# A change to a kernel

A Trainium2 kernel in raw Bass for eight cores. Each change is traced through the code before it is run; then its result is given, and at the end why.

## The inputs

From the reference program:

~~~python
D_MODEL = 1024
BATCH = 8
SEQ = 2048
DEPTH = 2
DEC_BATCH = 128
DEC_SEQ = 4
PAST_LEN = 16384
D_PLE = 256
EPS = 1e-6
A_GROUPS = 4
D_A = D_MODEL // 2
A_CH = D_A // A_GROUPS
CHUNK = 128
D_B = D_MODEL // 2
CONV_W = 3
C_GROUPS = 4
D_C = D_MODEL // 2
C_CH = D_C // C_GROUPS
POOL_WINDOWS = (2, 4, 8, 16)
MAX_WIN = 16
N_BRANCH = 3
SPLITS = (D_A, 2 * D_A, 2 * D_A + D_B, 2 * D_A + 2 * D_B, 2 * D_A + 3 * D_B, 2 * D_A + 3 * D_B + D_C)
D_IN_TOTAL = 2 * D_A + 3 * D_B + D_C + N_BRANCH * D_MODEL
D_FF = 2816
def setup_inputs(seed: int = 0) -> dict:
    key = jax.random.key(seed)
    ks = iter(jax.random.split(key, 48))
    def nrm(shape, scale):
        return jax.random.normal(next(ks), shape, jnp.float32) * scale
    def gain(shape):
        return 1.0 + nrm(shape, 0.05)
    L = DEPTH
    return {
        'x_prompt': nrm((BATCH, SEQ, D_MODEL), 1.0),
        'x_sample': nrm((DEC_BATCH, DEC_SEQ, D_MODEL), 1.0),
        'state_conv': nrm((L, DEC_BATCH, CONV_W - 1, D_B), 1.0),
        'state_pool': nrm((L, DEC_BATCH, MAX_WIN - 1, D_C), 1.0),
        'p_prompt': nrm((L, BATCH, SEQ, D_PLE), 1.0),
        'p_sample': nrm((L, DEC_BATCH, DEC_SEQ, D_PLE), 1.0),
        'g_ffn1': gain((L, D_MODEL)),
        'w_ffn1_up': nrm((L, D_MODEL, 2 * D_FF), D_MODEL ** -0.5),
        'w_ffn1_down': nrm((L, D_FF, D_MODEL), D_FF ** -0.5),
        'g_mix': gain((L, D_MODEL)),
        'w_in': nrm((L, D_MODEL, D_IN_TOTAL), D_MODEL ** -0.5),
        'a_ln_g': gain((L, D_A)),
        'a_ln_b': nrm((L, D_A), 0.02),
        'a_ws': nrm((L, A_GROUPS, CHUNK, CHUNK), 0.5 * CHUNK ** -0.5),
        'a_bs': 1.0 + nrm((L, A_GROUPS, CHUNK), 0.1),
        'a_out': nrm((L, D_A, D_MODEL), D_A ** -0.5),
        'b_conv': nrm((L, CONV_W, D_B), CONV_W ** -0.5),
        'b_out': nrm((L, D_B, D_MODEL), D_B ** -0.5),
        'c_w': nrm((L, C_GROUPS, C_CH, C_CH), C_CH ** -0.5),
        'c_scale': 1.0 + nrm((L, D_C), 0.1),
        'c_out': nrm((L, D_C, D_MODEL), D_C ** -0.5),
        'w_o': nrm((L, D_MODEL, D_MODEL), D_MODEL ** -0.5),
        'g_ffn2': gain((L, D_MODEL)),
        'w_ffn2_up': nrm((L, D_MODEL, 2 * D_FF), D_MODEL ** -0.5),
        'w_ffn2_down': nrm((L, D_FF, D_MODEL), D_FF ** -0.5),
        'g_ple': gain((L, D_MODEL)),
        'w_ple_gate': nrm((L, D_MODEL, D_MODEL), D_MODEL ** -0.5),
        'w_ple_proj': nrm((L, D_PLE, D_MODEL), D_PLE ** -0.5),
        'g_final': gain((D_MODEL,)),
    }
~~~

## The kernel

This version passes the check below. Parts that the changes do not touch are left out, as marked.

~~~python
import numpy as np
from contextlib import ExitStack
import concourse.bass as bass
import concourse.mybir as mybir
from concourse.bass_utils import run_bass_kernel_spmd
F32 = mybir.dt.float32
BF16 = mybir.dt.bfloat16
AF = mybir.ActivationFunctionType
ALU = mybir.AluOpType
L = 2
D = 1024
DFF = 2816
NF = DFF // 128
DIN = 6144
EPS = 1e-6
NUNIT = 20
UNIT = 1024
NTA = 3
NV = 56
TT = 1088
HEAD = 4
TAIL = 3
LAGS = {"down": (0, 1), "wo": (0, 2), "ple": (1, 3)}
APPLIES = {"down": 8, "wo": 2, "ple": 2, "up": 4, "u": 8, "xc": 8}
G_FFN1, G_MIX, G_FFN2, G_PLE, C_SCALE, B_CONV, LN_G, LN_B = 0, 8, 16, 24, 32, 36, 48, 52
MERGED = [4, 5, 6, 7, 16, 17, 18, 19]
BRANCHES = (1, 2, 0)
BRANCH_ROW = (0, 8, 12)
RSTDX_ENDS = [(4, 8), (8, 9)]
GROUPS = [[(0, 512), (512, 512)], [(0, 384), (384, 384), (768, 320)]]
PARTS = [[[("p", 0, 512)]] * 2, [[("p", 0, 384)]] * 2 + [[("p", 0, 256), ("s", 256, 64)]]]
BLOCKS = [[[0, 1, 2, 3], [4, 5, 6, 7]], [[0, 1, 2], [3, 4, 5], [6, 7, 8]]]
NBLK = [8, 9]
def group_of(t, i):
    return next(g for g, b in enumerate(BLOCKS[t]) if i in b)
def block(i):
    return i * 128, (64 if i == 8 else 128)
class Tally:
    def __init__(self):
        self.sems, self.value, self.after, self.make = {}, {}, {}, None
    def restart(self):
        self.value = {}
    def sem(self, name):
        if name not in self.sems:
            self.sems[name] = self.make(name)
        return self.sems[name]
    def tick(self, name, *key, by=1):
        self.value[name] = self.value.get(name, 0) + by
        self.after[name, key] = self.value[name]
        return self.sem(name), by
    def land(self, name, *key):
        return self.tick(name, *key, by=16)
    def done(self, name, *key):
        return self.sem(name), self.after.get((name, key), 1)
class Ring:
    def __init__(self):
        self.turn, self.held, self.at = 0, {}, {}
    def take(self, among, key, freed_by):
        i = among[self.turn % len(among)]
        self.turn += 1
        self.at[key] = (i, self.held.get(i))
        self.held[i] = freed_by
class CountingWalk:
    def matmul(self, *a, **k):
        return self
# ... lines 66 to 68 left out
    def __init__(self, e):
        self.e, self.seen = e, {}
    def wait_ge(self, sem, n):
        if self.seen.get(sem.num, 0) < n:
            self.seen[sem.num] = n
            self.e.wait_ge(sem, n)
def build_nc():
    nc = bass.Bass("TRN2", target_bir_lowering=False)
    def din(name, shape):
        return nc.dram_tensor(name, list(shape), F32, kind="ExternalInput").ap()
    def dout(name, shape):
        return nc.dram_tensor(name, list(shape), F32, kind="ExternalOutput").ap()
    x_d = din("xT", [8, 128, 2112])
# ... lines 82 to 97 left out
    T = Tally()
    tick, land, done = T.tick, T.land, T.done
    banks_ring, ringA, ringB, ringX, ringR, ringS, ringQ = (Ring() for _ in range(7))
    bank_at, tmpA_at, tmpB_at, xcb_at, rstd_at, stat_at, sq0_at = (r.at for r in (banks_ring, ringA, ringB, ringX, ringR, ringS, ringQ))
    ringX.held[0] = ("bd_cast",)
    slabs, unit_of, sent = {}, {}, []
    def plan_slabs(t, l):
        def ffn(w):
            for f in range(NF):
                slabs["up", t, l, w, f] = [(w_up[w][l, o, f], 8, 128) for o in range(2)]
            for d in range(8):
                slabs["down", t, l, w, d] = [(w_dn[w][l, d, :, a * 128:b * 128], b - a, 128) for a, b in ((0, 8), (8, 16), (16, NF))]
# ... lines 110 to 137 left out
    def send():
        while len(sent) < len(parts):
            n = len(sent)
            if n >= NUNIT and parts[n - NUNIT][0] not in last_use:
                return
            sent.append(parts[n])
            steps.append(("load", parts[n], last_use[parts[n - NUNIT][0]] if n >= NUNIT else None))
    def free_slab(key, event):
        last_use[key] = event
        send()
    def schedule():
        squares, sums, applies, late, jobs = [], [], [], [], []
        age = [0]
        def add(*step):
            steps.append(step)
        def item(*step):
            steps.append(step)
            age[0] += 1
            while squares and squares[0][0] <= age[0]:
                add("sq", *squares.pop(0)[1])
            while sums and sums[0][0] <= age[0]:
                stat()
            rate = APPLIES.get(step[0], 0)
            if step[0] == "ple" and applies and step[1] == 1 and applies[0][1] % 2:
                rate = 1
            if step[0] == "up" and not applies:
                for _ in range(min(len(late), 2)):
                    apply(late)
                    if not late:
                        for c in range(8):
# ... lines 168 to 171 left out
                for job in jobs.pop(0):
                    run_job(*job)
        def stat():
            t, n, d, g = sums.pop(0)[1]
            while any(entry[1] == (t, n, d, g) for entry in squares):
                add("sq", *squares.pop(0)[1])
            if (t, n, g) not in stat_at:
                ringS.take((6,) if (t, n) == (0, 8) else (6, 7), (t, n, g), ("ln", t, n, g))
            add("stat", t, n, d, g)
            if d == 7:
                scale(t, n, g)
        def scale(t, n, g):
            ringR.take((4 + g,) if (t, n) == (0, 8) else range(4), (t, n, g), ("apply", t, n, g, 7))
            add("rstd", t, n, g)
            for c in range(8):
                (late if (t, n) == (0, 8) else applies).append((t, n, g, c))
        def apply(queue):
            t, n, g, c = queue.pop(0)
            add("apply", t, n, g, c)
            if n == 8 and c % 2:
                add("yout", t, g, c // 2)
        def need(t, n, g):
            while any(entry[1][:2] == (t, n) and entry[1][3] == g for entry in sums):
                stat()
            while (t, n, g, 7) in applies:
                apply(applies)
            assert (t, n, g) in rstd_at
        def after_x(kind, t, n, d, g):
            sq_lag, sum_lag = LAGS[kind]
            if kind == "down" and g == len(GROUPS[t]) - 1:
                sum_lag = 2
            sums.append((age[0] + sum_lag, (t, n, d, g)))
            if n % 2 and d == 0:
                if g < 2:
                    ringB.take([g], ("sumsq", t, n, g), ("sqadd", t, n, 7, g))
                else:
                    ringX.take([0], ("sumsq", t, n, g), ("sqadd", t, n, 7, g))
            elif n % 2:
                ringA.take(range(NTA), ("sqf", t, n, d, g), ("sqadd", t, n, d, g))
            if sq_lag:
                squares.append((age[0] + sq_lag, (t, n, d, g)))
            else:
                add("sq", t, n, d, g)
        def bank(key, freed_by):
            banks_ring.take(free_banks, key, freed_by)
        def run_job(what, *k):
            if what == "sq0":
                ringQ.take(range(4), k, ("stat0",) + k)
                if k[2] == 0:
                    ringS.take((7,) if k[0] else (6, 7), (k[0], 0, k[1]), ("ln", k[0], 0, k[1]))
                add("sq0", *k)
            elif what == "rstd0":
                scale(k[0], 0, k[1])
            elif what == "biases":
                bank(("wsum", 0), ("biasmat", 0))
                bank(("wsum", 1), ("biasmat", 1))
                bank(("bdsum",), ("biassmat",))
                add("biases")
            else:
                add(what, *k)
        def first_norm(what, t, g, *chunks):
            return [(what, t, g, c) for c in chunks]
        add("setup")
        for q in range(4):
            add("xload", 0, q)
        add("vecs")
# ... lines 238 to 253 left out
        for t in range(2):
            G = GROUPS[t]
            ng = len(G)
            grp = range(ng)
            def ffn(l, w, t=t, ng=ng, grp=grp):
                n = 4 * l + 2 * w
                def up(f, g):
                    k = (t, l, w, f, g)
                    bank(("up_g",) + k, ("silu",) + k)
                    bank(("up_u",) + k, ("act",) + k)
                    ringA.take(range(NTA), ("silu",) + k, ("act",) + k)
                    need(t, n, g)
                    item("up", *k)
# ... lines 267 to 274 left out
                        add("state_in", l)
                    for g in grp:
                        up(f, g)
                    free_slab(("up", t, l, w, f), ("up_u", t, l, w, f, ng - 1))
                if w == 0:
                    add("pload", t, l)
                def down(d, g):
                    k = (t, l, w, d, g)
                    bank(("down",) + k, ("res",) + k)
                    item("down", *k)
                    after_x("down", t, n + 1, d, g)
                for d in range(8 - TAIL):
                    for g in grp:
# ... lines 288 to 296 left out
                def pc():
                    k = pcs_due.pop(0)
                    bank(("pc",) + k, ("pcs",) + k)
                    add("pc", *k)
# ... lines 301 to 326 left out
                def sgate():
                    k = sg_due.pop(0)
                    bank(("sg",) + k, ("sgb",) + k)
                    ringB.take(range(2), ("sgb",) + k, ("sgmul",) + k)
                    add("sgate", *k)
# ... lines 332 to 379 left out
                        after_x("wo", t, 4 * l + 2, d, g)
                        if g == ng - 1:
                            free_slab(("wo", t, l, d), ("wo", t, l, d, g))
            def ple(l, t=t, ng=ng, grp=grp):
                for g in grp:
                    need(t, 4 * l + 3, g)
                    for d in range(8):
                        k = (t, l, d, g)
                        bank(("pg",) + k, ("psig",) + k)
                        bank(("pp",) + k, ("pmul",) + k)
                        ringA.take(range(NTA), ("psig",) + k, ("pmul",) + k)
                        ringB.take(range(2), ("pmul",) + k, ("padd",) + k)
                        item("ple", *k)
                        after_x("ple", t, 4 * l + 4, d, g)
                        if g == ng - 1:
                            free_slab(("pg", t, l, d), ("pg",) + k)
                            if d % 4 == 3:
                                free_slab(("pp", t, l, d // 4), ("pp",) + k)
            for l in range(L):
                ffn(l, 0)
                mixer(l)
                ffn(l, 1)
                if l == L - 1:
                    assert not jobs
                    if t == 0:
                        for c in range(8):
                            add("xstage", c)
                        jobs += [[], [], first_norm("sq0", 1, 0, 0)]
                        jobs += [first_norm("stat0", 1, 0, c - 1) + first_norm("sq0", 1, 0, c) for c in range(1, 8)]
                        jobs += [first_norm("stat0", 1, 0, 7) + [("rstd0", 1, 0)]]
                        for g in (1, 2):
                            jobs += [first_norm("sq0", 1, g, 0, 1)]
                            jobs += [first_norm("stat0", 1, g, c - 2, c - 1) + first_norm("sq0", 1, g, c, c + 1) for c in (2, 4, 6)]
                            jobs += [first_norm("stat0", 1, g, 6, 7) + [("rstd0", 1, g)]]
                ple(l)
        while sums:
            stat()
        while applies:
            apply(applies)
    schedule()
    assert len(sent) == len(parts)
    with ExitStack() as es:
        def sb(name, shape, dt=F32):
            return es.enter_context(nc.sbuf_tensor("sb_" + name, list(shape), dt))
        xT = sb("xT", [128, 8, TT])
        hT = sb("hT", [128, 8, TT], BF16)
        R = sb("R", [128, 22, TT], BF16)
# ... lines 427 to 430 left out
        rstd = [sb(f"rstd{i}", [128, 512]) for i in range(6)]
        cinp = sb("cinp", [128, 2 + 1024])
        cins = sb("cins", [128, 4, 96])
        xcb = [sb(f"xcb{i}", [128, 15 + 512]) for i in range(3)]
        xcs = sb("xcs", [128, 4, 304])
# ... lines 436 to 440 left out
        ones_bf = sb("ones_bf", [128, 128], BF16)
# ... lines 442 to 450 left out
        banks = [es.enter_context(nc.psum_tensor(f"bank{i}", [128, 512], F32)) for i in range(8)]
        T.make = lambda name: es.enter_context(nc.semaphore("s_" + name))
# ... lines 453 to 457 left out
        def slab_views(key):
            return [units[unit_of[key, q]][:, 0:kc * c].rearrange("p (k c) -> p k c", c=c) for q, (_, kc, c) in enumerate(slabs[key])]
        def part_in(key, q):
            return done(f"unit{unit_of[key, q]}", key, q)
        def v_block(i):
            return R[:64, 20, 0:512] if i == 8 else v_rows[:, i * 512:(i + 1) * 512]
        def vcol(l, off, c):
            o = l * NV + off + c
            return vec_sb[:, o:o + 1]
        def gain_col(n, c):
            if n == 8:
                return vec_sb[:, L * NV + c:L * NV + c + 1]
            return vcol(n // 4, (G_FFN1, G_MIX, G_FFN2, G_PLE)[n % 4], c)
        def cols(t, g):
            c0, n = GROUPS[t][g]
            return c0, n, slice(c0, c0 + n)
        def stat_bank(t, nn, g):
            return banks[stat_at[t, nn, g][0]]
        def x_rows(c):
            return R[:, 4 + 2 * c:6 + 2 * c, :].rearrange("p a t -> p (a t)").bitcast(F32)
        def x_of(t, nn, c, cs):
            return x_rows(c)[:, cs] if (t, nn) == (1, 0) else xT[:, c, cs]
        def sq0_rows(key, n):
            o = sq0_at[key][0] * 512
            return R[:, 20:22, :].rearrange("p a t -> p (a t)")[:, o:o + n]
        def square(t, g, d):
            c0, n = GROUPS[t][g]
            if t:
                return R[:, d, c0:c0 + n]
            if g == 0:
                return R[:, d // 2, (d % 2) * 512:(d % 2) * 512 + 512]
            rows = (cinp[:, :] if d < 4 else xcs[:, :, :].rearrange("p a t -> p (a t)")).bitcast(BF16)
            return rows[:, (d % 4) * 512:(d % 4) * 512 + 512]
        def sum_rows(t, nn, g):
            if g < 2:
                i, freed = tmpB_at["sumsq", t, nn, g]
                return tmpB[i], freed
            i, freed = xcb_at["sumsq", t, nn, g]
            return xcb[i], freed
        def sqf_rows(*key):
            i, freed = tmpA_at[("sqf",) + key]
            return tmpA[i], freed
        def conv_runs(t, l, j, g):
            c0 = GROUPS[t][g][0]
            return [(cinp, 2 + c0 + o, 1, o, m) if what == "p" else (cins[:, j, :], 32, 16, o, m) for what, o, m in PARTS[t][g]]
        def tensor_program(e):
            w = Waits(e)
            def take(*key):
                b, freed = bank_at[key]
                if freed:
                    w.wait_ge(*done(*freed))
                return banks[b]
            def chain(out, pairs, each=None):
                last = None
                for i, (lt, rh) in enumerate(pairs):
                    if each:
                        w.wait_ge(*done(*each(i)))
                    last = e.matmul(out, lt, rh, start=(i == 0), stop=(i == len(pairs) - 1))
                return last
            def weights(*key):
                for q in range(len(slabs[key])):
                    w.wait_ge(*part_in(key, q))
                return slab_views(key)
            def take_stat(t, nn, g):
                freed = stat_at[t, nn, g][1]
                if freed:
                    w.wait_ge(*done(*freed))
                return stat_bank(t, nn, g)
            def from_h(t, nn, g, b, wt, cs, m):
                pairs = [(wt[:, kk, 0:m], hT[:, kk, cs]) for kk in range(8)]
                return chain(b, pairs, lambda kk: ("apply", t, nn, g, kk))
            for st in steps:
                kind, k = st[0], st[1:]
                if kind == "stat0":
                    t, g, c = k
                    n = cols(t, g)[1]
                    w.wait_ge(*done("consts"))
                    w.wait_ge(*done("sq0", *k))
                    e.matmul(take_stat(t, 0, g)[:, :n], ones_bf[:], sq0_rows(k, n), start=(c == 0), stop=(c == 7)).then_inc(*tick("stat0", *k))
                elif kind == "biases":
                    w.wait_ge(*done("bd_cast"))
                    for l in range(L):
                        b = take("wsum", l)
                        e.matmul(b[:, :], ones_bf[:], wsT_b[:, 4 * l:4 * l + 4, :], start=True, stop=True).then_inc(*tick("wsum", l))
                    b = take("bdsum")
                    e.matmul(b[:, :], ones_bf[0:64, :], bd_b[:, :, :], start=True, stop=True).then_inc(*tick("bdsum"))
                elif kind == "stat":
                    t, nn, d, g = k
                    c0, n, cs = cols(t, g)
                    if nn % 2:
                        if d == 7:
                            w.wait_ge(*done("sqadd", t, nn, d, g))
                            e.matmul(take_stat(t, nn, g)[:, :n], ones_bf[:], hT[:, 7, cs], start=True, stop=True).then_inc(*tick("stat", t, nn, g))
                        continue
                    w.wait_ge(*done("sq", t, nn, d, g))
                    src = square(t, g, d) if nn == 8 else (R if nn % 4 == 0 else hT)[:, d, cs]
                    last = e.matmul(take_stat(t, nn, g)[:, :n], ones_bf[:], src, start=(d == 0), stop=(d == 7))
                    if d == 7:
                        last.then_inc(*tick("stat", t, nn, g))
                elif kind == "up":
                    t, l, wh, f, g = k
# ... lines 559 to 563 left out
                    b = take("up_u", *k)
                    from_h(t, nn, g, b[:, :n], wu, cs, 128).then_inc(*tick("up_u", *k))
                elif kind == "down":
                    t, l, wh, d, g = k
# ... lines 568 to 578 left out
                elif kind == "v":
# ... lines 580 to 582 left out
                    b = take("v", *k)
                    chain(b[:m, :], [(hT[:, kk, t0:t0 + m], wv[kk // 2][:, kk % 2, :]) for kk in range(8)]).then_inc(*tick("v", *k))
                elif kind == "conv":
                    t, l, j, g = k
                    c0, n, cs = cols(t, g)
                    for wt, what in zip(weights("conv", t, l, j), ("cg", "xb", "bg")):
                        b = take(what, *k)
                        from_h(t, 4 * l + 1, g, b[:, :n], wt, cs, 128).then_inc(*tick(what, *k))
                elif kind == "pc":
                    t, l, j, g = k
# ... lines 593 to 595 left out
                    b = take("pc", *k)
                    e.matmul(b[:, :n], cw_b[:, l, j, :], R[:, 16 + j, cs], start=True, stop=True).then_inc(*tick("pc", *k))
                elif kind == "sgate":
                    t, l, j, g = k
# ... lines 600 to 639 left out
        def scalar_program(e):
            w = Waits(e)
            def tmpA_for(*key):
                i, freed = tmpA_at[key]
                if freed:
                    w.wait_ge(*done(*freed))
                return tmpA[i]
            def bank_of(*key):
                w.wait_ge(*done(*key))
                return banks[bank_at[key][0]]
            for st in steps:
                kind, k = st[0], st[1:]
                if kind == "sq0":
                    t, g, c = k
                    c0, n, cs = cols(t, g)
                    freed = sq0_at[k][1]
                    if freed:
                        w.wait_ge(*done(*freed))
                    w.wait_ge(*(done("xst%d" % c, c) if t else done("xin%d%d" % (g, c // 2), g, c // 2)))
                    e.activation(out=sq0_rows(k, n), in_=x_of(t, 0, c, cs), func=AF.Square).then_inc(*tick("sq0", *k))
                elif kind == "sq":
                    t, nn, d, g = k
                    c0, n, cs = cols(t, g)
                    if nn % 2:
                        w.wait_ge(*done("res", t, nn // 4, (nn % 4) // 2, d, g))
                    elif nn % 4:
# ... lines 666 to 675 left out
                    else:
                        dst = (R if nn % 4 == 0 else hT)[:, d, cs]
                    e.activation(out=dst, in_=xT[:, d, cs], func=AF.Square).then_inc(*tick("sq", *k))
                elif kind == "rstd":
                    t, nn, g = k
                    c0, n, cs = cols(t, g)
                    i, freed = rstd_at[k]
                    w.wait_ge(*done("consts"))
                    e.activation(out=scr[:, 0:1], in_=epsb[:, 0:1], func=AF.Ln)
                    if freed:
                        w.wait_ge(*done(*freed))
                    w.wait_ge(*(done("stat", t, nn, g) if nn else done("stat0", t, g, 7)))
                    e.activation(out=rstd[i][:, :n], in_=stat_bank(t, nn, g)[:, :n], func=AF.Ln, bias=epsb[:, 0:1], scale=1.0).then_inc(*tick("ln", *k))
                    w.wait_ge(*done("ln", *k))
                    e.activation(out=rstd[i][:, :n], in_=rstd[i][:, :n], func=AF.Exp, scale=-0.5).then_inc(*tick("rstd", *k))
                elif kind == "up":
                    n = cols(k[0], k[4])[1]
                    src = bank_of("up_g", *k)
                    e.activation(out=tmpA_for("silu", *k)[:, :n], in_=src[:, :n], func=AF.Silu).then_inc(*tick("silu", *k))
                elif kind == "u":
                    t, l, j, g = k
                    c0, n, cs = cols(t, g)
                    src = bank_of("u", *k)
                    e.activation(out=R[:, j, cs], in_=src[:, :n], func=AF.Gelu_apprx_tanh).then_inc(*tick("ugelu", *k))
                elif kind == "v":
                    t, l, i = k
# ... lines 702 to 704 left out
                    if i == 8 and l:
                        w.wait_ge(*done("va_out", l - 1))
                    e.activation(out=dst, in_=src[:m, :], func=AF.Gelu_apprx_tanh, accum_out=vstat[:m, i, 0:1]).then_inc(*tick("vgelu", *k))
                    w.wait_ge(*done("vgelu", *k))
                    e.activation(out=tmpA_for("vsq", *k)[:m, :], in_=dst, func=AF.Square, accum_out=vstat[:m, i, 1:2]).then_inc(*tick("vsq", *k))
                elif kind == "vstats":
                    w.wait_ge(*done("vvar", *k))
                    e.activation(out=vstat[:, :, 7], in_=vstat[:, :, 4], func=AF.Ln).then_inc(*tick("vln", *k))
                    w.wait_ge(*done("vln", *k))
                    e.activation(out=vstat[:, :, 5], in_=vstat[:, :, 7], func=AF.Exp, scale=-0.5).then_inc(*tick("vexp", *k))
                elif kind == "vn":
                    t, l, i = k
                    _, m = block(i)
                    w.wait_ge(*done("vnmr", t, l))
                    src = vg_s[:, :] if i == 8 else v_block(i)
                    e.activation(out=v_block(i), in_=src, func=AF.Identity, scale=vstat[:m, i, 5:6], bias=vstat[:m, i, 6:7]).then_inc(*tick("vn", *k))
                    if i == 8:
                        w.wait_ge(*done("vn", *k))
                        e.activation(out=vg_s[:, :], in_=vg_s[:, :], func=AF.Identity, scale=vstat[:m, i, 5:6], bias=vstat[:m, i, 6:7]).then_inc(*tick("vhat", l))
                elif kind == "conv":
                    n = cols(k[0], k[3])[1]
                    src = bank_of("cg", *k)
                    e.activation(out=tmpA_for("ccopy", *k)[:, :n], in_=src[:, :n], func=AF.Copy).then_inc(*tick("ccopy", *k))
                elif kind == "taps":
                    t, l, j, g = k
# ... lines 730 to 749 left out
                elif kind == "pc":
# ... lines 751 to 753 left out
                    w.wait_ge(*done("vec"))
                    e.activation(out=R[:, 12 + j, cs], in_=src[:, :n], func=AF.Copy, scale=vcol(l, C_SCALE, j)).then_inc(*tick("pcs", *k))
                elif kind == "merge":
                    n = cols(k[0], k[3])[1]
                    src = bank_of("gate", *k)
                    e.activation(out=tmpA_for("gsig", *k)[:, :n], in_=src[:, :n], func=AF.Sigmoid).then_inc(*tick("gsig", *k))
                elif kind == "ple":
                    n = cols(k[0], k[3])[1]
                    src = bank_of("pg", *k)
                    e.activation(out=tmpA_for("psig", *k)[:, :n], in_=src[:, :n], func=AF.Sigmoid).then_inc(*tick("psig", *k))
        def vector_program(e):
            w = Waits(e)
            taps_before = pool_before = None
            def tmpB_for(*key):
                i, freed = tmpB_at[key]
                if freed:
                    w.wait_ge(*done(*freed))
                return tmpB[i]
            def bank_of(*key):
                w.wait_ge(*done(*key))
                return banks[bank_at[key][0]]
            for st in steps:
# ... lines 776 to 804 left out
                            last = e.scalar_tensor_tensor(out=biass[:, l, js], in0=b[:, bs], scalar=lnb_k[:, l, j:j + 1], in1=biass[:, l, js],
                                                          op0=ALU.mult, op1=ALU.add)
                    last.then_inc(*tick("biassmat"))
                elif kind == "apply":
                    t, nn, g, c = k
                    c0, n, cs = cols(t, g)
                    r = rstd[rstd_at[t, nn, g][0]]
                    w.wait_ge(*done("vec"))
                    w.wait_ge(*done("rstd", t, nn, g))
                    if (t, nn) == (1, 0):
                        w.wait_ge(*done("pg", 0, L - 1, 7, 0 if c0 + n <= 512 else 1))
                    dst = xT if nn == 8 else hT
                    e.scalar_tensor_tensor(out=dst[:, c, cs], in0=x_of(t, nn, c, cs), scalar=gain_col(nn, c), in1=r[:, :n],
                                           op0=ALU.mult, op1=ALU.mult).then_inc(*tick("apply", *k))
                elif kind == "up":
                    t, l, wh, f, g = k
                    c0, n, cs = cols(t, g)
                    w.wait_ge(*done("silu", *k))
                    if l == 0 and wh == 0:
                        if f >= 20:
                            w.wait_ge(*done("stat0", t, len(GROUPS[t]) - 1, 7))
                        elif t == 1 and f >= 4:
                            w.wait_ge(*done("apply", 1, 0, 2, (f - 4) // 2))
                        elif t == 1:
                            w.wait_ge(*done("stat", 0, 8, 0))
                    b = bank_of("up_u", *k)
                    e.tensor_tensor(out=R[:, f, cs], in0=tmpA[tmpA_at[("silu",) + k][0]][:, :n], in1=b[:, :n], op=ALU.mult).then_inc(*tick("act", *k))
# ... lines 832 to 843 left out
                    w.wait_ge(*done("sq", *k))
                    if d:
                        if d > 1:
                            w.wait_ge(*done("sqadd", t, nn, d - 1, g))
                        e.tensor_tensor(out=hT[:, 7, cs] if d == 7 else total, in0=total, in1=sqf_rows(*k)[0][:, :n],
                                        op=ALU.add).then_inc(*tick("sqadd", *k))
                elif kind == "vstats":
                    t, l = k
                    w.wait_ge(*done("consts"))
                    w.wait_ge(*done("vsq", t, l, NBLK[t] - 1))
                    e.tensor_scalar(out=vstat[:, :, 2], in0=vstat[:, :, 0], scalar1=1.0 / 512.0, scalar2=None, op0=ALU.mult).then_inc(*tick("vmean", *k))
                    e.tensor_tensor(out=vstat[:, :, 3], in0=vstat[:, :, 0], in1=vstat[:, :, 0], op=ALU.mult).then_inc(*tick("vsum2", *k))
                    w.wait_ge(*done("vsum2", *k))
# ... lines 857 to 862 left out
                elif kind == "convh":
# ... lines 864 to 868 left out
                    w.wait_ge(*done("ws_cast"))
                    e.tensor_copy(out=cinp[:, 0:2], in_=hist_c[:, l, j, :]).then_inc(*tick("convh", *k))
                elif kind == "conv":
                    t, l, j, g = k
# ... lines 873 to 902 left out
                elif kind == "convs":
                    t, l, j = k
                    w.wait_ge(*done("cin", t, l, j, len(GROUPS[t]) - 1))
                    w.wait_ge(*done("convh", t, l, j))
                    e.tensor_copy(out=hist_c[:, l, j, :], in_=cinp[:, 1024:1026]).then_inc(*tick("convs", *k))
                elif kind == "xc":
                    t, l, j, g = k
# ... lines 910 to 916 left out
                    if g or t:
                        pt, pg = (t, g - 1) if g else (t - 1, len(GROUPS[t - 1]) - 1)
                        w.wait_ge(*done("xcs", pt, l, j, pg))
                    e.tensor_copy(out=buf[:, 0:15], in_=hist_p[:, l, j, :]).then_inc(*tick("xch", *k))
                    w.wait_ge(*done("xccopy", *k))
                    w.wait_ge(*done("xch", *k))
                    for what, po, m in PARTS[t][g]:
# ... lines 924 to 932 left out
                        for q in range(1, j + 2):
                            kk, lo = (2 ** (q - 1)) * sh, (2 ** q - 1) * sh
                            dst = lev[(q - 1) % 2][:, 0:tot]
                            if q > 1:
                                w.wait_ge(*done("lev", k, what, q - 1))
                            e.tensor_tensor(out=dst[:, lo:tot], in0=cur[:, lo:tot], in1=cur[:, lo - kk:tot - kk], op=ALU.add).then_inc(*tick("lev", k, what, q))
                            cur = dst
                        w.wait_ge(*done("lev", k, what, j + 1))
                        out = R[:, 16 + j, c0 + po:c0 + po + m]
                        if t == 0 and g == 0:
# ... lines 943 to 952 left out
                    e.tensor_copy(out=hist_p[:, l, j, :], in_=buf[:, m:m + 15]).then_inc(*tick("xcs", *k))
# ... lines 954 to 973 left out
                elif kind == "merge":
# ... lines 975 to 982 left out
                    else:
# ... lines 984 to 987 left out
                        dst = acc[:, :n] if br == BRANCHES[1] else R[:, MERGED[d], cs]
                        e.tensor_tensor(out=dst, in0=acc[:, :n], in1=ta[:, :n], op=ALU.add).then_inc(*tick("mg", *k))
                elif kind == "wo":
                    t, l, d, g = k
                    c0, n, cs = cols(t, g)
                    b = bank_of("wo", *k)
                    e.tensor_tensor(out=xT[:, d, cs], in0=xT[:, d, cs], in1=b[:, :n], op=ALU.add).then_inc(*tick("wores", *k))
                elif kind == "ple":
                    t, l, d, g = k
# ... lines 997 to 1001 left out
                    w.wait_ge(*done("pmul", *k))
                    e.tensor_tensor(out=xT[:, d, cs], in0=xT[:, d, cs], in1=tb[:, :n], op=ALU.add).then_inc(*tick("padd", *k))
        def gpsimd_program(e):
            w = Waits(e)
            for st in steps:
# ... lines 1007 to 1022 left out
                elif kind == "setup_loads":
                    e.dma_start(out=cw_b[:], in_=c_w.rearrange("l g c d -> c l g d")).then_inc(*land("cw"))
                elif kind == "load":
                    (key, q), event = k
# ... lines 1027 to 1031 left out
                    u = unit_of[key, q]
                    e.dma_start(out=units[u][:, 0:kc * c], in_=src).then_inc(*land(f"unit{u}", key, q))
                elif kind == "pload":
                    t, l = k
                    c0, c1 = (1024, 2112) if t else (0, 1024)
                    if t or l:
                        pt, pl = (t, 0) if l else (t - 1, 1)
                        w.wait_ge(*done("pp", pt, pl, 7, len(GROUPS[pt]) - 1))
                    e.dma_start(out=pT[:, :, 0:c1 - c0], in_=p_d[l, :, :, c0:c1].rearrange("k p t -> p k t")).then_inc(*land("pin", t, l))
                elif kind == "vn" and k[2] == 8:
                    l = k[1]
# ... lines 1043 to 1047 left out
        def sync_program(e):
            w = Waits(e)
            for st in steps:
                kind, k = st[0], st[1:]
                if kind == "vecs":
                    e.dma_start(out=vec_sb[:], in_=vecs).then_inc(*land("vec"))
                elif kind == "xload":
                    g, q = k
                    c0, n, cs = cols(0, g)
                    if g:
                        for part in range(2):
                            w.wait_ge(*part_in(("up", 0, 0, 0, 0), part))
                    e.dma_start(out=xT[:, 2 * q:2 * q + 2, cs], in_=x_d[2 * q:2 * q + 2, :, cs].rearrange("c p t -> p c t")).then_inc(*land("xin%d%d" % (g, q), g, q))
                elif kind == "xstage":
                    c = k[0]
                    w.wait_ge(*done("down", 0, L - 1, 1, 7, 1))
                    e.dma_start(out=x_rows(c), in_=x_d[c, :, 1024:2112]).then_inc(*land("xst%d" % c, c))
                elif kind == "xback":
                    c = k[0]
                    w.wait_ge(*done("yout%d" % (c // 2), 0, 1, c // 2))
                    e.dma_start(out=xT[:, c, :], in_=x_d[c, :, 1024:2112]).then_inc(*land("xre%d" % c, c))
                elif kind == "yout":
                    t, g, q = k
                    c0, n, cs = cols(t, g)
                    w.wait_ge(*done("apply", t, 8, g, 2 * q + 1))
                    o = t * 1024 + c0
                    e.dma_start(out=y_d[2 * q:2 * q + 2, :, o:o + n].rearrange("c p t -> p c t"), in_=xT[:, 2 * q:2 * q + 2, cs]).then_inc(*land("yout%d" % q, t, g, q))
                elif kind == "setup_loads":
                    w.wait_ge(*done("up_u", 0, 0, 0, HEAD - 1, 0))
                    e.dma_start(out=wsT_f, in_=wsT_d.rearrange("l g s t -> s (l g) t")).then_inc(*land("wsin"))
                    e.dma_start(out=bd_f, in_=bd_d.rearrange("l g s t -> s (l g) t")).then_inc(*land("bdin"))
                    for l in range(L):
                        e.dma_start(out=bias4[:, l, :], in_=bias4_d[l].partition_broadcast(128)).then_inc(*land("biasin"))
                        e.dma_start(out=biass[:, l, :], in_=biass_d[l].partition_broadcast(128)).then_inc(*land("biasin"))
                elif kind == "state_in":
                    l = k[0]
                    if l:
                        w.wait_ge(*done("conv_out", l - 1))
                        w.wait_ge(*done("pool_out", l - 1))
                        w.wait_ge(*done("va", l - 1))
                    else:
                        w.wait_ge(*done("stat", 0, 8, 1))
                    e.dma_start(out=cins[:, :, 0:32], in_=sconv[l]).then_inc(*land("stc", l))
                    e.dma_start(out=xcs[:, :, 0:240], in_=spool[l]).then_inc(*land("stp", l))
                    e.dma_start(out=lng[:, :], in_=lng_d[l].partition_broadcast(64)).then_inc(*land("lnin", l, 0))
                    e.dma_start(out=lnb[:, :], in_=lnb_d[l].partition_broadcast(64)).then_inc(*land("lnin", l))
                elif kind == "vn" and k[2] == 8:
                    l = k[1]
                    w.wait_ge(*done("va", l))
                    e.dma_start(out=va_s[l], in_=vg_s[:, :]).then_inc(*land("va_out", l))
                elif kind == "conv_out":
                    l = k[0]
                    w.wait_ge(*done("convs", 1, l, 3))
                    e.dma_start(out=conv_p[l], in_=hist_c[:, l, :, :]).then_inc(*land("conv_out", l, 0))
                    e.dma_start(out=conv_s[l], in_=cins[:, :, 64:96]).then_inc(*land("conv_out", l))
                elif kind == "pool_out":
                    l = k[0]
                    w.wait_ge(*done("xcs", 1, l, 3, 2))
                    w.wait_ge(*done("xccopy", 1, l, 3, 2))
                    e.dma_start(out=pool_p[l], in_=hist_p[:, l, :, :]).then_inc(*land("pool_out", l, 0))
                    e.dma_start(out=pool_s[l], in_=xcs[:, :, 64:304]).then_inc(*land("pool_out", l))
            for name in ("va_out", "conv_out", "pool_out") + tuple("yout%d" % q for q in range(4)):
                w.wait_ge(T.sem(name), T.value[name])
# ... lines 1111 to 1128 left out
    def tiled(w, c):
        w = f(w)
        k = w.shape[1] // 128
        return f(w.reshape(L, k, 128, w.shape[2] // c, c).transpose(0, 3, 2, 1, 4).reshape(L, w.shape[2] // c, 128, k * c))
# ... lines 1133 to 1171 left out
        rows = np.concatenate([xpr[c], xsa[sl].transpose(1, 0, 2).reshape(64, D)])
# ... lines 1173 to 1176 left out
        rows = np.concatenate([ppr[:, c], psa[:, sl].transpose(0, 2, 1, 3).reshape(L, 64, 256)], axis=1)
# ... lines 1178 to 1180 left out
_NC_CACHE = {}
# ... lines 1182 to 1188 left out
    rows = [np.asarray(r[c]["yT"]).reshape(D, 2112).T for c in range(8)]
# ... lines 1190 to 1201 left out
~~~

## The check

Each version is built for the chip and then run in the instruction-level simulator with its race detector on. The run must end, and the outputs must be finite and agree with the reference within bounds. A version can fail by a data race, a semaphore race, a deadlock, NaN or inf, wrong values, a read of memory that it has not written, or a refusal by the build. The simulator fills memory that was never written with NaN and refuses most reads of bytes that still belong to an earlier tile. The race detector takes semaphore waits and drains, with what follows from them, as order. Queue order serves between TensorE's matmuls and transposes, except in the row-tile case below; on another engine it does not order a compute instruction's write after an earlier compute instruction's read, whatever the distance. It also counts as data races, when nothing orders them, two engines on one PSUM bank and 32-partition quadrant, reads included; two matmuls from different row tiles of one tiling mode into one bank and quadrant; and two Pool instructions in which different Q7 cores both read or both write the same 16 partitions, the cores being counted from each operand's start partition. A wait on an engine's compute instruction covers its earlier compute instructions. Most reads of SBUF or PSUM bytes last written under another tensor's name are refused, padding included.

## Change 1, to the kernel above

~~~diff
--- before.py
+++ after.py
@@ -26,7 +26,6 @@
 MERGED = [4, 5, 6, 7, 16, 17, 18, 19]
 BRANCHES = (1, 2, 0)
 BRANCH_ROW = (0, 8, 12)
-RSTDX_ENDS = [(4, 8), (8, 9)]
 GROUPS = [[(0, 512), (512, 512)], [(0, 384), (384, 384), (768, 320)]]
 PARTS = [[[("p", 0, 512)]] * 2, [[("p", 0, 384)]] * 2 + [[("p", 0, 256), ("s", 256, 64)]]]
 BLOCKS = [[[0, 1, 2, 3], [4, 5, 6, 7]], [[0, 1, 2], [3, 4, 5], [6, 7, 8]]]
@@ -158,7 +157,7 @@
             while sums and sums[0][0] <= age[0]:
                 stat()
             rate = APPLIES.get(step[0], 0)
-            if step[0] == "ple" and applies and step[1] == 1 and applies[0][1] % 2:
+            if step[0] == "ple" and applies and (step[1] == 1 and applies[0][1] % 2 or applies[0][:2] == (1, 0)):
                 rate = 1
             if step[0] == "up" and not applies:
                 for _ in range(min(len(late), 2)):
@@ -175,8 +174,8 @@
             t, n, d, g = sums.pop(0)[1]
             while any(entry[1] == (t, n, d, g) for entry in squares):
                 add("sq", *squares.pop(0)[1])
-            if (t, n, g) not in stat_at:
-                ringS.take((6,) if (t, n) == (0, 8) else (6, 7), (t, n, g), ("ln", t, n, g))
+            if (t, n, g) not in stat_at and (n % 2 == 0 or d == 7):
+                ringS.take((6, 7), (t, n, g), ("ln", t, n, g))
             add("stat", t, n, d, g)
             if d == 7:
                 scale(t, n, g)
@@ -195,7 +194,7 @@
                 stat()
             while (t, n, g, 7) in applies:
                 apply(applies)
-            assert (t, n, g) in rstd_at
+            assert (t, n, g) in rstd_at or (t, n) == (1, 0)
         def after_x(kind, t, n, d, g):
             sq_lag, sum_lag = LAGS[kind]
             if kind == "down" and g == len(GROUPS[t]) - 1:
@@ -218,16 +217,23 @@
             if what == "sq0":
                 ringQ.take(range(4), k, ("stat0",) + k)
                 if k[2] == 0:
-                    ringS.take((7,) if k[0] else (6, 7), (k[0], 0, k[1]), ("ln", k[0], 0, k[1]))
+                    ringS.take((6, 7), (0, 0, k[1]), ("ln", 0, 0, k[1]))
                 add("sq0", *k)
             elif what == "rstd0":
                 scale(k[0], 0, k[1])
+            elif what == "statx":
+                ringS.take((6, 7), (1, 0) + k, ("ln", 1, 0) + k)
+                add("statx", *k)
+                add("rstd", 1, 0, *k)
             elif what == "biases":
                 bank(("wsum", 0), ("biasmat", 0))
                 bank(("wsum", 1), ("biasmat", 1))
                 bank(("bdsum",), ("biassmat",))
                 add("biases")
             else:
+                if what == "sqx" and k[0]:
+                    for g in range(3):
+                        ringX.take(range(3), ("sqx", k[0], g), ("sqxadd", k[0], g))
                 add(what, *k)
         def first_norm(what, t, g, *chunks):
             return [(what, t, g, c) for c in chunks]
@@ -278,6 +284,10 @@
                     free_slab(("up", t, l, w, f), ("up_u", t, l, w, f, ng - 1))
                 if w == 0:
                     add("pload", t, l)
+                if (t, l, w) == (0, L - 1, 1):
+                    for c in range(8):
+                        add("xpre", c)
+                    jobs.extend([[], []] + [[("sqx", c)] for c in range(8)] + [[("statx", 0), ("statx", 1)], [("statx", 2)]])
                 def down(d, g):
                     k = (t, l, w, d, g)
                     bank(("down",) + k, ("res",) + k)
@@ -383,6 +393,8 @@
             def ple(l, t=t, ng=ng, grp=grp):
                 for g in grp:
                     need(t, 4 * l + 3, g)
+                    if (t, l, g) == (0, L - 1, 1):
+                        applies.extend((1, 0, gg, c) for gg in range(3) for c in range(8))
                     for d in range(8):
                         k = (t, l, d, g)
                         bank(("pg",) + k, ("psig",) + k)
@@ -404,13 +416,6 @@
                     if t == 0:
                         for c in range(8):
                             add("xstage", c)
-                        jobs += [[], [], first_norm("sq0", 1, 0, 0)]
-                        jobs += [first_norm("stat0", 1, 0, c - 1) + first_norm("sq0", 1, 0, c) for c in range(1, 8)]
-                        jobs += [first_norm("stat0", 1, 0, 7) + [("rstd0", 1, 0)]]
-                        for g in (1, 2):
-                            jobs += [first_norm("sq0", 1, g, 0, 1)]
-                            jobs += [first_norm("stat0", 1, g, c - 2, c - 1) + first_norm("sq0", 1, g, c, c + 1) for c in (2, 4, 6)]
-                            jobs += [first_norm("stat0", 1, g, 6, 7) + [("rstd0", 1, g)]]
                 ple(l)
         while sums:
             stat()
@@ -475,6 +480,14 @@
             return banks[stat_at[t, nn, g][0]]
         def x_rows(c):
             return R[:, 4 + 2 * c:6 + 2 * c, :].rearrange("p a t -> p (a t)").bitcast(F32)
+        def x_pre(c):
+            o = c % 3 * 2
+            return hT[:, o:o + 2, :].rearrange("p a t -> p (a t)").bitcast(F32)
+        def rstd_rows(t, nn, g):
+            c0, n, cs = cols(t, g)
+            if (t, nn) == (1, 0):
+                return xcs[:, :, :].rearrange("p a t -> p (a t)")[:, cs]
+            return rstd[rstd_at[t, nn, g][0]][:, :n]
         def x_of(t, nn, c, cs):
             return x_rows(c)[:, cs] if (t, nn) == (1, 0) else xT[:, c, cs]
         def sq0_rows(key, n):
@@ -486,7 +499,7 @@
                 return R[:, d, c0:c0 + n]
             if g == 0:
                 return R[:, d // 2, (d % 2) * 512:(d % 2) * 512 + 512]
-            rows = (cinp[:, :] if d < 4 else xcs[:, :, :].rearrange("p a t -> p (a t)")).bitcast(BF16)
+            rows = cinp[:, :].bitcast(BF16) if d < 4 else R[:, 20:22, :].rearrange("p a t -> p (a t)")
             return rows[:, (d % 4) * 512:(d % 4) * 512 + 512]
         def sum_rows(t, nn, g):
             if g < 2:
@@ -534,6 +547,11 @@
                     w.wait_ge(*done("consts"))
                     w.wait_ge(*done("sq0", *k))
                     e.matmul(take_stat(t, 0, g)[:, :n], ones_bf[:], sq0_rows(k, n), start=(c == 0), stop=(c == 7)).then_inc(*tick("stat0", *k))
+                elif kind == "statx":
+                    g = k[0]
+                    c0, n, cs = cols(1, g)
+                    w.wait_ge(*done("sqxadd", 7, g))
+                    e.matmul(take_stat(1, 0, g)[:, :n], ones_bf[:], hT[:, 6, cs], start=True, stop=True).then_inc(*tick("statx", g))
                 elif kind == "biases":
                     w.wait_ge(*done("bd_cast"))
                     for l in range(L):
@@ -655,8 +673,22 @@
                     freed = sq0_at[k][1]
                     if freed:
                         w.wait_ge(*done(*freed))
-                    w.wait_ge(*(done("xst%d" % c, c) if t else done("xin%d%d" % (g, c // 2), g, c // 2)))
-                    e.activation(out=sq0_rows(k, n), in_=x_of(t, 0, c, cs), func=AF.Square).then_inc(*tick("sq0", *k))
+                    w.wait_ge(*done("xin%d%d" % (g, c // 2), g, c // 2))
+                    e.activation(out=sq0_rows(k, n), in_=xT[:, c, cs], func=AF.Square).then_inc(*tick("sq0", *k))
+                elif kind == "sqx":
+                    c = k[0]
+                    w.wait_ge(*done("xpre%d" % (c % 3), c))
+                    for g in range(3):
+                        n, cs = cols(1, g)[1:]
+                        if c:
+                            i, freed = xcb_at["sqx", c, g]
+                            if freed:
+                                w.wait_ge(*done(*freed))
+                            dst = xcb[i][:, :n]
+                        else:
+                            w.wait_ge(*done("xcs", 0, L - 1, 3, 1))
+                            dst = rstd_rows(1, 0, g)
+                        e.activation(out=dst, in_=x_pre(c)[:, cs], func=AF.Square).then_inc(*tick("sqx", c, g))
                 elif kind == "sq":
                     t, nn, d, g = k
                     c0, n, cs = cols(t, g)
@@ -679,15 +711,16 @@
                 elif kind == "rstd":
                     t, nn, g = k
                     c0, n, cs = cols(t, g)
-                    i, freed = rstd_at[k]
+                    freed = rstd_at[k][1] if k in rstd_at else None
+                    row = rstd_rows(*k)
                     w.wait_ge(*done("consts"))
                     e.activation(out=scr[:, 0:1], in_=epsb[:, 0:1], func=AF.Ln)
                     if freed:
                         w.wait_ge(*done(*freed))
-                    w.wait_ge(*(done("stat", t, nn, g) if nn else done("stat0", t, g, 7)))
-                    e.activation(out=rstd[i][:, :n], in_=stat_bank(t, nn, g)[:, :n], func=AF.Ln, bias=epsb[:, 0:1], scale=1.0).then_inc(*tick("ln", *k))
+                    w.wait_ge(*(done("stat", t, nn, g) if nn else done("statx", g) if t else done("stat0", t, g, 7)))
+                    e.activation(out=row, in_=stat_bank(t, nn, g)[:, :n], func=AF.Ln, bias=epsb[:, 0:1], scale=1.0).then_inc(*tick("ln", *k))
                     w.wait_ge(*done("ln", *k))
-                    e.activation(out=rstd[i][:, :n], in_=rstd[i][:, :n], func=AF.Exp, scale=-0.5).then_inc(*tick("rstd", *k))
+                    e.activation(out=row, in_=row, func=AF.Exp, scale=-0.5).then_inc(*tick("rstd", *k))
                 elif kind == "up":
                     n = cols(k[0], k[4])[1]
                     src = bank_of("up_g", *k)
@@ -808,13 +841,16 @@
                 elif kind == "apply":
                     t, nn, g, c = k
                     c0, n, cs = cols(t, g)
-                    r = rstd[rstd_at[t, nn, g][0]]
                     w.wait_ge(*done("vec"))
                     w.wait_ge(*done("rstd", t, nn, g))
+                    if (t, nn) == (0, 7):
+                        w.wait_ge(*done("sqx", 7, 2))
+                        w.wait_ge(*done("statx", 2))
                     if (t, nn) == (1, 0):
+                        w.wait_ge(*done("xst%d" % c, c))
                         w.wait_ge(*done("pg", 0, L - 1, 7, 0 if c0 + n <= 512 else 1))
                     dst = xT if nn == 8 else hT
-                    e.scalar_tensor_tensor(out=dst[:, c, cs], in0=x_of(t, nn, c, cs), scalar=gain_col(nn, c), in1=r[:, :n],
+                    e.scalar_tensor_tensor(out=dst[:, c, cs], in0=x_of(t, nn, c, cs), scalar=gain_col(nn, c), in1=rstd_rows(t, nn, g),
                                            op0=ALU.mult, op1=ALU.mult).then_inc(*tick("apply", *k))
                 elif kind == "up":
                     t, l, wh, f, g = k
@@ -822,7 +858,7 @@
                     w.wait_ge(*done("silu", *k))
                     if l == 0 and wh == 0:
                         if f >= 20:
-                            w.wait_ge(*done("stat0", t, len(GROUPS[t]) - 1, 7))
+                            w.wait_ge(*(done("stat", 0, 8, 1) if t else done("stat0", 0, 1, 7)))
                         elif t == 1 and f >= 4:
                             w.wait_ge(*done("apply", 1, 0, 2, (f - 4) // 2))
                         elif t == 1:
@@ -847,6 +883,17 @@
                             w.wait_ge(*done("sqadd", t, nn, d - 1, g))
                         e.tensor_tensor(out=hT[:, 7, cs] if d == 7 else total, in0=total, in1=sqf_rows(*k)[0][:, :n],
                                         op=ALU.add).then_inc(*tick("sqadd", *k))
+                elif kind == "sqx":
+                    c = k[0]
+                    for g in range(3):
+                        n, cs = cols(1, g)[1:]
+                        summed = rstd_rows(1, 0, g)
+                        if c:
+                            w.wait_ge(*done("sqx", c, g))
+                            if c > 1:
+                                w.wait_ge(*done("sqxadd", c - 1, g))
+                            e.tensor_tensor(out=hT[:, 6, cs] if c == 7 else summed, in0=summed, in1=xcb[xcb_at["sqx", c, g][0]][:, :n],
+                                            op=ALU.add).then_inc(*tick("sqxadd", c, g))
                 elif kind == "vstats":
                     t, l = k
                     w.wait_ge(*done("consts"))
@@ -1058,6 +1105,12 @@
                         for part in range(2):
                             w.wait_ge(*part_in(("up", 0, 0, 0, 0), part))
                     e.dma_start(out=xT[:, 2 * q:2 * q + 2, cs], in_=x_d[2 * q:2 * q + 2, :, cs].rearrange("c p t -> p c t")).then_inc(*land("xin%d%d" % (g, q), g, q))
+                elif kind == "xpre":
+                    c = k[0]
+                    w.wait_ge(*done("up_u", 0, L - 1, 1, NF - 1, 1))
+                    if c > 2:
+                        w.wait_ge(*done("sqx", c - 3, 2))
+                    e.dma_start(out=x_pre(c), in_=x_d[c, :, 1024:2112]).then_inc(*land("xpre%d" % (c % 3), c))
                 elif kind == "xstage":
                     c = k[0]
                     w.wait_ge(*done("down", 0, L - 1, 1, 7, 1))
@@ -1087,6 +1140,7 @@
                         w.wait_ge(*done("va", l - 1))
                     else:
                         w.wait_ge(*done("stat", 0, 8, 1))
+                        w.wait_ge(*done("apply", 1, 0, 2, 7))
                     e.dma_start(out=cins[:, :, 0:32], in_=sconv[l]).then_inc(*land("stc", l))
                     e.dma_start(out=xcs[:, :, 0:240], in_=spool[l]).then_inc(*land("stp", l))
                     e.dma_start(out=lng[:, :], in_=lng_d[l].partition_broadcast(64)).then_inc(*land("lnin", l, 0))
~~~

### Trace

1. Hunks, in the diff's order.
 - `RSTDX_ENDS` goes.
 - `item`: rate 1 for `ple` steps also while the head of `applies` is (1,0).
 - `stat`: a stat bank (6 or 7) is taken for odd n only at d == 7, and (0,8) may use both banks.
 - `need`: the assert exempts (1,0).
 - `run_job`: sq0 is for t=0 only; `statx` takes ringS and adds `rstd`; `sqx` takes ringX three times for c>0.
 - `ffn` (0,1,1): adds `xpre` 0..7 and queues jobs. `ple`: queues the 24 (1,0) applies. The old jobs go.
 - New views: `x_pre` (hT rows 0..5), `rstd_rows` (xcs for (1,0)); `square` for g=1, d≥4 moves from xcs to R rows 20,21.
 - Tensor `statx`; scalar `sqx` and `rstd`; vector `apply`, `up`, `sqx`; sync `xpre` and `state_in`.

2. Sizes. `x_pre(c)`: two hT rows, 2×1088 bf16 = 2176 bf16 = 1088 f32; the source is 1024:2112 = 1088. xcs is 4×304 = 1216 f32, and `cs` reaches 1088. xcb is 527 wide, n ≤ 384. R rows 20,21 hold 2176 bf16, and (d%4)*512+512 ≤ 2048. All fit. Each operand is in SBUF, and the matmul of `hT[:, 6, cs]` is bf16 against bf16 ones.

3. `xpre` writes hT rows 0..5 after `done("up_u",0,1,1,NF-1,1)`. Who else uses hT then? The n=6 applies were consumed by up. Earlier readers are TensorE matmuls, and up_u of the last f and g is the last of them; matmuls complete in order. Next, n=7 squares: for odd n they go to tmpA and tmpB/xcb sums, with the d=7 total into `hT[:, 7, cs]`. The applies of (0,7) write hT rows 0..7 for t=0, columns 0..1023. They wait for `sqx 7 2` and `statx 2`. Row 6 is written by sqxadd 7, row 7 by sqadd: disjoint.

4. DMA reuse: xpre c>2 waits `sqx(c-3,2)`, the last of ScalarE's three reads of that slot; the wait covers the earlier ones. Semaphore `xpre%d`: c and c+3 share one, but xpre c+3 is issued only after sqx c, which itself waited for xpre c. Values 16, 32, 48 are unambiguous.

5. `sqx` on ScalarE, c=0: destination is xcs through `rstd_rows`, after `xcs(0,1,3,1)`. Who used xcs before? At t=0 xcs holds no sample block (state_in is for t=1, PARTS[0] has only "p"); the old `square` for nn=8 is moved off it. Pool levels use `lev`, whose location is left out. `xcs` is a vector tick after the last pool copy of l=1, so vector's earlier work is covered whichever buffer lev is. Scalar's `xccopy` went into buf, xcb.
 c>0 goes to xcb[i] with ringX `freed`. The previous holder for slots: the pool convolutions' events, presumably xcs of j=3 etc. With t=0 there is no g=2, so n=7 sums use tmpB, not xcb. For c=1, g=0..2 hold three slots; c=2 waits `sqxadd(1,g)`.

6. The vector side: c=0 does nothing. c=1 waits sqx(1,g), which covers scalar's sqx(0,g) as an earlier ScalarE instruction; in0 = xcs, out = xcs in place. c>1 waits sqxadd(c-1,g). c=7 writes hT row 6 as bf16. Its hT row 6 readers are the up matmuls, reached through xpre's wait: sqx 0 waits xpre, which waits up_u; transitive. Good.

7. `statx` on TensorE waits sqxadd(7,g) and takes ringS. Then `rstd` waits statx g and writes xcs through `rstd_rows`: WAR/WAW against vector's sqxadd, closed by statx waiting on sqxadd(7,g). `rstd_at` has no (1,0) key, so freed is None and `row` is xcs. Then Exp in place after ln.

8. Is the order of steps sound? Question: can the n=7 stat wait on something after? The jobs are popped by `down` items, presumably; the trigger is in left-out lines 168-171. Jobs: 2 empty, 8 sqx, 2 statx lists = 12. Downs in this ffn: 8×2 = 16 items. If each item of the right kind pops one, all 12 pop before `assert not jobs` after ffn. If the pop sits with the age clock for `down` items, up-items may not pop since jobs are added after up. The old code's jobs spanned 2+1+7+1+2×5=21 entries, during ple (16 items) plus up: so popping must occur also on other kinds of step, and the assert, which stood before them, still stands. With 16 downs the assert holds provided downs pop.

9. Vector order and deadlock. `apply(0,7,g)` waits sqx(7,2) and statx(2), emitted earlier in steps if the jobs ran during down. `need(0,7,g)` runs in ple, after. But can a (0,7) apply be emitted inside down, before statx? Applies rate for "down" is 8. sums for (0,7,7,g) are due sum_lag after the last downs; g=0's d=7: order of the tail is d=5..7 for g=0, then g=1 (TAIL 3, left out), so (7,g0) is item 13 and lag 1 puts the stat at item 14; job 12 popped at item 12. A statx at item 12 precedes it. The semaphore lookup uses `after.get((name,key),1)`: ticks are recorded as the programs are walked, and the class CountingWalk suggests a first walk records all, so later order is resolved.

10. ringS conflict: statx 0,1,2 take banks in turn; n=7 sums take theirs at d==7 only. That delayed allocation for odd n is legal as only d==7 writes a bank. For even n, accumulating stats hold the bank from d=0. ple's n=8: stats of g=0 and g=1 for (0,8): each takes one ring bank; g=0 runs d=0..7 fully, then g=1. Alternating, two holders at most. Take waits for the previous holder's `ln`. statx 2 waits on ln(1,0,0), from rstd emitted just after statx 0: no cycle. For n=6 or other t=1 even sums with three groups, wo interleaves g per d? n=4l+2 is even: three groups, each opened at d=0 before closing would exceed two banks; the loop shape is left out, but ringS there was (6,7) before too, and stays.

11. (0,8) squares with g=1, d≥4 into R rows 20,21. Who uses those rows? `x_rows(c)`= rows 4+2c..5+2c, c=7 gives 18,19; no clash. down reads R row 20,21 by act; the (0,8) squares follow down in time, gated by padd after pg after applies. Square g=0 uses R rows 0..3. Then t=1 up f≥20 writes rows 20,21: wait `stat(0,8,1)`, TensorE's read of them finished. sq0 no longer runs for t=1, so the old stat0 wait is rightly replaced. Up f<4 waits stat(0,8,0), reading rows 0..3.

12. f=4..19 waits apply(1,0,2,(f-4)//2): x_rows of chunk (f-4)//2. Vector did those itself, all emitted before through need? `need(1,0,g)` only drains while (1,0,g,7) is in applies for that g; so g=0 is emitted before up(0,0), g=1 before up(0,1), g=2 before up(0,2). HEAD order may run f=0..3 for g=0 first; row 4 is first written at f=4. By then all g passed if HEAD covers f<4 over each g. At f=4 g=0 comes after HEAD's g=2. Fine.

13. (1,0) applies write hT, in ple of (0,1) after need(0,7,1). But ple's own matmuls read hT for t=0 columns. Applies (1,0,0) write columns 0..383, waits pg(0,1,7,0): last pg reader of group 0; columns 384..767 reach group 1, so wait pg(..,1). For ple g=1's items, rate 1 applies up to one per item: g=1's d=0 may emit (1,0,0,0), closed by pg(7,0) already issued. A (1,0,1,·) apply waits pg(7,1), the group-1 final ple item. Deadlock question: only 8 items in g=1; applies 0..7 are group 0, exactly rate 1 each. Group 1 applies would be item 9, none. But the head could be (0,8,0) at g=1? `scale(0,8,·)` goes to `late`. (0,7,1) is drained by need before the extend, so (1,0,0,0) heads at once. If a g=1 item emits more than one, it deadlocks; `rate = 1` forbids it, provided lines 168-171 do not add.

14. rstd_rows(1,0) in xcs persists until apply(1,0,2,7): `state_in` waits for that. Other xcs writers: none before l=0, t=1. hist unaffected. In xcs at the (0,8) squares: moved. cinp for d<4 remains; its earlier user is conv.

15. x_of (1,0) reads R rows through `xst`: xstage waits down(0,1,1,7,1) and apply waits xst. apply previously got xst through sq0; now explicit. xback rewrites xT for t=1 unaffected.

16. ringX afterwards: t=1 pool takes slots whose freed is sqxadd(6 or 7,g). Also ("sumsq",1,n,2) takes slot 0. Held `freed` waits cover vector's read; the writer of xcb in sum is vector, same as reader, with a wait if the left-out lines 832-843 use freed. sqx's freed from pool: event printed elsewhere, unseen.

17. Weighing: the riskiest access is xpre's DMA over hT with sqxadd into row 6, closed by the up_u wait and by the (0,7) apply's waits on `sqx` 7,2 and `statx` 2. The next is job draining, in unseen lines. No fault follows from printed lines; the forecast is a pass, the residual risk being a race or deadlock in the left-out scheduling.

Verdict before the run: it passes the check (chance of passing: 71 in 100).

### Result

The version passed the check.

## Why change 1 passed

A near version deadlocked:

~~~text
DeadlockException: Deadlock detected!
simulate(): machine quiescent with 5 timeline(s) still parked — deadlock:
  Core 0: PE waits for ACT, ACT waits for PE.
  Core 0: PE is stuck at I-8102 (EventSemaphore, just before kernel.py:554): s_ln (Sem136) is 14 and must be >= 18. ACT I-22369 (Activation, kernel.py:721) would add 1, but comes 1 instruction after I-22368, where ACT is stuck; 30 more instructions would add to it.
  Core 0: ACT is stuck at I-22368 (EventSemaphore, just before kernel.py:721): s_statx (Sem172) is 0 and must be >= 1. PE I-8103 (Matmult, kernel.py:554) would add 1, but comes 1 instruction after I-8102, where PE is stuck; 2 more instructions would add to it.
[cut]
~~~

From that version to this one:

~~~diff
--- before.py
+++ after.py
@@ -175,5 +175,5 @@
             while any(entry[1] == (t, n, d, g) for entry in squares):
                 add("sq", *squares.pop(0)[1])
-            if (t, n, g) not in stat_at:
+            if (t, n, g) not in stat_at and (n % 2 == 0 or d == 7):
                 ringS.take((6, 7), (t, n, g), ("ln", t, n, g))
             add("stat", t, n, d, g)
~~~

The easiest place to break is the pair of stat banks. `statx` now takes `ringS.take((6, 7), ...)` while `down` for the last t=0 FFN is still forming its n=7 sums. For odd n the TensorE `stat` step writes a bank only at `d == 7`; for smaller d it just does `continue`. In the near version `if (t, n, g) not in stat_at:` claimed a bank at d=0 anyway, and named `("ln", t, n, g)` as the event that frees it.

With two groups, both banks were then held by n=7 before `statx` came. `take_stat(1, 0, g)` therefore waited for an n=7 `ln`, which ScalarE issues only after the `rstd` of `statx` 0 in its own queue. The message shows that circle: PE waits for `s_ln` to go from 14 to 18, and ACT waits for `s_statx`, still 0, which the PE instruction just behind that wait would raise.

The added `and (n % 2 == 0 or d == 7)` moves the claim to the moment the bank is written, so `statx` takes its bank from an owner whose `ln` comes earlier in step order. The deciding rule comes from the code, that the event which frees a bank must be reachable without anything that TensorE issues behind its wait for that bank, which in this kernel earlier step order gives, and the message shows what happens when it is not.

On a chip. No chip run of this version is shown, and a pass in the simulator leaves that open.

The trace in hindsight. The forecast was right. Step 10 decided it: it saw that odd n needs a bank only at d == 7, and that `statx` 2 waits for the `ln` queued just after `statx` 0. It did not ask what an early claim at d=0 would do to `statx`, so the risk closed only in part.

Step 11's "down reads R row 20,21 by act" is loosely put, not wrong in substance: `act` is VectorE's write of those rows, and `down` is the TensorE step that uses them.

Step 13 goes too far with "If a g=1 item emits more than one, it deadlocks". `item` appends its own step first, so with one extra apply the first (1,0,1) apply would still follow the last `ple` step of group 1.

Step 16 is false in two places. `sqx` for c=7 takes all three `ringX` slots, so the events left there are `sqxadd` 7 only, not "6 or 7". The sum row is also not written by VectorE alone: at d=0 no `sqf` slot is taken and VectorE adds nothing, so the ScalarE `sq` must write the row first.

Steps 8, 9 and 12 rested on left-out lines for job popping, the down tail and HEAD order, step 16 on an unseen ringX event. The pass settles, for this run, that the jobs drain in time and that no `apply` is emitted too early to finish.

To carry over. When a change inserts a new user of a ring of PSUM banks among steps already open, check for each claim whether the event that frees its slot is issued earlier in step order on its engine, and whether the slot is claimed before it is written.
